# A change to a kernel

A Trainium2 kernel in raw Bass. Each change is traced through the code before it is run; then its result is given, and at the end why.

## The inputs

From the reference program:

~~~python
D_MODEL = 1024
BATCH = 1
SEQ = 512
DEPTH = 1
MEM_LEN = 256
HEAD_DIM = 64
ATTN_WIDTH = D_MODEL // 2
N_Q_HEADS = ATTN_WIDTH // HEAD_DIM
N_KV_HEADS = N_Q_HEADS // 4
Q_PER_KV = N_Q_HEADS // N_KV_HEADS
WINDOW = 128
BLOCK = 128
CONV_CH = D_MODEL // 4
CONV_WIDTH = 31
MEM_WIDTH = D_MODEL // 4
N_MEM_HEADS = MEM_WIDTH // HEAD_DIM
MIX_WIDTH = ATTN_WIDTH + CONV_CH + MEM_WIDTH
ROPE_THETA = 500000.0
ROPE_DIM = HEAD_DIM // 4
D_FF = 256 * math.ceil(8 * D_MODEL / 3 / 256)
EPS = 1e-6
Q_COLS = N_Q_HEADS * HEAD_DIM
KV_COLS = N_KV_HEADS * HEAD_DIM
GLU_COLS = 2 * CONV_CH
MQ_COLS = N_MEM_HEADS * HEAD_DIM
IN_COLS = Q_COLS + 2 * KV_COLS + GLU_COLS + MQ_COLS
SPLITS = [Q_COLS, Q_COLS + KV_COLS, Q_COLS + 2 * KV_COLS, Q_COLS + 2 * KV_COLS + GLU_COLS]
DEPTH_2 = 2
N_MIXERS = 2
N_HEADS = 16
N_KV_HEADS_2 = 4
GROUP = N_HEADS // N_KV_HEADS_2
IDX_HEADS = 8
IDX_DIM = 64
TOPK_MAX = 256
Q_BLOCK = 128
ROPE_THETA_2 = 10000.0
CONV_WIDTH_2 = 3
NORM_EPS = 1e-6
def setup_inputs(seed=0):
    out = dict(first_inputs(seed))
    for name, value in second_inputs(seed + 1).items():
        if name != "x":
            out[name + "_2"] = value
    return out
def setup_inputs(seed=0):
    import zlib
    import numpy as np
    out = dict(_drawn_inputs(seed))
    spreads = {}
    factors = {'g_q': 7.972,
     'g_k': 7.877,
     'sinks': 64.0,
     'b_dw': 3.859,
     'g_conv_ln': 2.918,
     'b_conv_ln': 8.0,
     'g_mem': 8.0,
     'g_mq': 8.0,
     'g_mk': 8.0,
     'norm1_g_2': 4.602,
     'norm2_g_2': 7.299,
     'attn_q_norm_g_2': 8.0,
     'attn_k_norm_g_2': 8.0,
     'idx_k_ln_g_2': 8.0,
     'idx_k_ln_b_2': 8.0}
    for name, (base, spread) in spreads.items():
        noise = np.random.default_rng([zlib.crc32(name.encode()), seed]).standard_normal(out[name].shape)
        drawn = base * np.exp(spread * noise) if base else spread * noise
        out[name] = __import__('jax').numpy.asarray(drawn.astype(out[name].dtype))
    for name, factor in factors.items():
        out[name] = (out[name] * factor).astype(out[name].dtype)
    return out
~~~

## The kernel

This version passes the check below. Parts that the changes do not touch are left out, as marked.

~~~python
from contextlib import ExitStack
import math
import numpy as np
import concourse.bass as bass
from concourse import mybir
ALU = mybir.AluOpType
ACT = mybir.ActivationFunctionType
F32 = mybir.dt.float32
F32R = mybir.dt.float32r
BF16 = mybir.dt.bfloat16
I32 = mybir.dt.int32
AX_X = mybir.AxisListType.X
P = 128
T = 512
D = 1024
KC = D // P
# ... lines 17 to 19 left out
TT = T // P
# ... lines 21 to 23 left out
RING = 4
LEAD = 3
WT = KC * P
DOWN_CUTS = (0, 6, 12, 17, 22)
UP_JOBS = 2 * FC
DOWN_JOBS = 4 * KC
# ... lines 30 to 49 stand in the diff
PAD_A = CONV_A - 1
PAD_B = CONV_B - 1
# ... lines 52 to 60 left out
PI_B = float(np.float32(np.round((TWO_PI - PI_A) * 2 ** 21) / 2 ** 21))
PI_C = float(np.float32(TWO_PI - PI_A - PI_B))
# ... lines 63 to 80 left out
    def at(self, key):
        assert self.keys[self.given] == key, (key, self.keys[self.given])
        self.given += 1
        return self.sem
def build(nc, A, out):
    ctx = ExitStack()
    with ctx:
# ... lines 88 to 136 left out
        ones = keep("ones", P)
        cols = keep("cols", NCOLS)
        modc = keep("modc", 2 * 6 * KC)
# ... lines 140 to 155 left out
        c_over = over[:, :, KC - 1, :]
        c_apart = ada_raw[:, 2 * T:4 * T].rearrange("p (s t) -> p s t", s=2)
        c_room = nc.dram_tensor("c_room", (P, 2 * T), F32).ap().rearrange("p (s t) -> p s t", s=2)
        ada_tile = (ada_raw[:, 0:2 * T].rearrange("p (s t) -> p s t", s=2), over[:, :, KC - 2, :], over[:, :, KC - 3, :])
        tab_one, tab_two, tab_sin, tab_cos = (ada_raw[:, n * T:(n + 1) * T] for n in range(4))
        def bank(n):
            return ps[:, n * T:(n + 1) * T]
        def chunk(t, k, width=T):
            return t[:, k * width:(k + 1) * width]
        def col(name, n=0, count=1):
            at = COLS[name][0] + n
            return cols[:, at:at + count]
# ... lines 168 to 174 left out
        TILES_A = ["g0", "a0", "kA", "g1", "a1", "vA", "qA0", "qA1", "qA2", "qA3", "mq0", "mq1",
                   "mk0", "mk1", "mv0", "mv1"]
        TILES_B = ["ki", "wi", "qi0", "qi1", "qi2", "qi3", "vB0", "vB1", "kB0", "kB1"] + [f"qB{t}" for t in range(8)]
        first_job, at = {}, 0
        for stage, count in (("ffn0", UP_JOBS + DOWN_JOBS), ("mixA", len(TILES_A)), ("outA", KC),
                             ("ffn1", UP_JOBS + DOWN_JOBS), ("mixB", len(TILES_B)), ("outB", KC),
                             ("ffn2", UP_JOBS + DOWN_JOBS), ("mixC", 3 * KC), ("outC", KC),
                             ("ffn3", UP_JOBS + DOWN_JOBS)):
# ... lines 183 to 217 left out
        ada_done = sem("ada_done")
# ... lines 219 to 243 left out
        RAW = {n: first_job[stage] for n, stage in enumerate(("ffn0", "mixA", "ffn1", "mixB", "ffn2", "mixC", "ffn3"))}
        RAW_PAIRS = {n: 2 if n == 0 else 1 for n in RAW}
# ... lines 246 to 253 stand in the diff
            same = [q for q in range(r) if ADA_SLOTS[q] == ADA_SLOTS[r]]
            return same[-1] if same else None
        def raw_halves(n):
            return (raw2_hi, raw2_lo) if n == 4 else (h_hi, h_lo)
        def shift_of(n):
            return modc[:, 3 * (n - 3) * KC:(3 * (n - 3) + 1) * KC]
        def shift_sum(n, s):
            return tmp[:, 3 * T + s * P:3 * T + s * P + (8 if n == 3 and s == 1 else P)]
# ... lines 262 to 271 left out
        HEADS = [t for t in TILES_A + TILES_B if has_norm(t) or has_rope(t)]
# ... lines 273 to 275 left out
        def step_of_rope(t):
            if t == "ki":
                return 6
            at = (TILES_A if t in TILES_A else TILES_B).index(t)
            return at + 4 if t[0] == "k" else at + 2
# ... lines 281 to 287 stand in the diff
        sq_read = Marks(sem("sq_read"), SQUARES)
        h_scaled = Marks(sem("h_scaled"), SCALED)
# ... lines 290 to 297 left out
        h_roped = Marks(sem("h_roped"), ROPES)
# ... lines 299 to 323 left out
        evac = Marks(sem("evac"), [t for t in TILES_A + TILES_B if is_token_major(t) or t == "ki" or t[0] == "g"])
# ... lines 325 to 406 left out
        TOP_EARLY = sum(before + between for before, between in TOPS_AT.values())
        TAPS_AT = {2: 3, 3: 3, 4: 6, 5: 6, 6: 5, 7: 6, 8: 3, 9: 5, 10: 5, 11: 4, 12: 3}
        LATE_TAPS = 2 * CONV_A - sum(TAPS_AT.values())
# ... lines 410 to 416 left out
        TAB = ["ang", "turns", "whole", "r1p", "r1", "r2p", "r2", "r3p", "r3", "clamp"]
        d_conv = Marks(sem("d_conv"), [(t, c) for c in range(2) for t in range(CONV_A)])
# ... lines 419 to 426 stand in the diff
                        ("tabB", "sin"), ("tabB", "abs"), ("tabB", "cos"), "stdB"])
        shift_acc = Marks(sem("shift_acc"), [(n, q, k) for n in SHIFTED for q in range(2) for k in range(KC)])
        g_misc = Marks(sem("g_misc"), [("tabA", s) for s in ["pos"] + TAB] + ["mem_sq", "mem_sum4", "mem_sum2", "mem_sum"] +
                       [("tabB", s) for s in ["pos"] + TAB])
        p_misc = Marks(sem("p_misc"), ["mem_total", "mem_spread", "conv_total", "conv_var", "conv_spread", "shift3", "ki_total", "shift4", "shift5", "shift6"])
# ... lines 432 to 446 left out
        def after(eng, marks, key):
            eng.wait_ge(marks.sem, marks.value[key])
# ... lines 449 to 469 left out
        def half_of(n, name):
            slot = {"A11": 0, "A12": 0, "S3": 1, "S2": 2, "S4": 2, "S1": 3, "A22": 3}[name]
            at = ((first_job[f"ffn{n}"] + slot) % RING) * WT
            return at + (HW if name in ("A12", "S4", "A22") else 0)
        def raw_half(n, u, which):
            slot = (unit_job(n, u) + which // 2) % RING
# ... lines 476 to 511 left out
        def _(sp):
            def load(first, i, step, src):
                slot, width = first % RING, src.shape[-1]
                sp.wait_ge(w_lo_done, i * step + (first + 1))
                sp.dma_start(w_raw[:, slot * WT:slot * WT + width], src).then_inc(w_in[slot], 16)
# ... lines 517 to 550 left out
            def swap_halves(t):
# ... lines 552 to 564 left out
                for head in range(0, P, HD):
                    for to, of in ((head, head + half), (head + half, head)):
                        sp.dma_start(turned(t)[to:to + half, :], straight(t)[of:of + half, :]).then_inc(rot_sem(t)[0], 16)
# ... lines 568 to 593 left out
        def _(pool):
            def c_again(stage):
                pool.wait_ge(c_stored, 16)
                pool.wait_ge(ada_done, ADA_FIRST[stage])
                pool.dma_start(c_row(stage), c_room).then_inc(c_in, 16)
            def ada_load(r):
                slot = ADA_SLOTS[r]
                if ada_before(r) is not None:
                    pool.wait_ge(ada_done, ada_before(r) + 1)
                pool.dma_start(ada_tile[slot], A["ada_w"][r].rearrange("p (s t) -> p s t", s=2)).then_inc(ada_in[slot], 16)
            def ada_rows(n):
                stage = f"ffn{n}"
                pool.wait_ge(job_done, first_job[stage] + UP_JOBS + RING)
                if n == 0:
                    pool.dma_start(c_over, A["c_row"].rearrange("p (s t) -> p s t", s=2)).then_inc(c_in, 16)
                else:
                    c_again(stage)
                placed = False
                for r in range(ADA_FIRST[stage], ADA_FIRST[stage] + ADA_COUNT[stage]):
# ... lines 613 to 615 left out
                            after(pool, a_misc, (("tabA", "tabB")[n], "cos"))
                    ada_load(r)
# ... lines 618 to 628 stand in the diff
                pool.wait_ge(w_hi_done, first + 1)
                pool.wait_ge(w_lo_done, first + RING)
                for half in range(2):
                    at = slot * WT + half * WT // 2
                    low = pool.tensor_tensor(w_lo[:, at:at + WT // 2], w_raw[:, at:at + WT // 2],
                                             f32(w_hi[:, at:at + WT // 2]), ALU.subtract)
                low.then_inc(w_lo_done, 1)
            def tables(which, positions, freq, turn):
                pool.wait_ge(hid_done, (turn - 1) * FC + 12)
                if turn == 2:
                    after(pool, h_roped, "qA3")
                    pool.wait_ge(ada_done, ADA_FIRST["ffn1"])
# ... lines 641 to 652 left out
                pool.tensor_scalar(tab_two, tab_one, 1.0 / TWO_PI, ROUNDER, ALU.mult, ALU.add).then_inc(did("turns"), 1)
# ... lines 654 to 662 left out
            tables("tabA", "positions", col("freq_a"), 1)
            ada_rows(0)
            for j in range(LEAD):
                split(first_job["mixA"] + j)
# ... lines 667 to 671 left out
            def halve_memory(part, done, before):
                after(pool, g_misc, before)
# ... lines 674 to 683 stand in the diff
                    pool.tensor_tensor(qA[:, :], memx[:, :], memx[:, :], ALU.mult).then_inc(g_misc.at("mem_sq"), 1)
                    halve_memory(4, "mem_sum4", "mem_sq")
# ... lines 686 to 688 left out
                if j == 11:
                    after(pool, a_misc, "mem_hi")
# ... lines 691 to 698 stand in the diff
                        after(pool, g_kept, group)
                        to, _ = group_places(True, group)
                        high, _ = group_places(False, group)
                        kept = kept_turned(group).rearrange("p (k t) -> p k t", k=2)
                        pool.tensor_tensor(to, kept, f32(high), ALU.subtract).then_inc(g_low.at(group), 1)
# ... lines 704 to 720 stand in the diff
                    after(pool, i_sum, (1, 5))
                if j == 11:
                    after(pool, i_sum, (2, 1))
# ... lines 724 to 734 stand in the diff
                for n, ((s_hi, s_lo), (m_hi, m_lo)) in enumerate(pairs):
                    if ready:
# ... lines 737 to 739 left out
                    mm = pe.matmul(dest, s_lo, m_hi, start=False, stop=last and n == len(pairs) - 1)
# ... lines 741 to 748 left out
            def norm_total(n):
                pe.wait_ge(ss_done, (KC + 1) * (n + 1))
                for b in range(TT):
                    mm = pe.matmul(bank(6)[:, b:b + 1], ssum[:, b * P:(b + 1) * P], ones[:, 0:1], start=True, stop=True)
                mm.then_inc(total_done, 1)
            def idle(count):
                for _ in range(count):
                    pe.matmul(bank(7)[:, 0:P], ones[:, :], ones[:, :], start=True, stop=True)
            def norm_spread(n):
                if n == 0:
                    pe.wait_ge(identity_in, 16)
                pe.wait_ge(rstd_done, n + 1)
                for b in range(TT):
# ... lines 762 to 776 stand in the diff
                    for k in range(KC):
                        pe.wait_ge(raw_lo_done, n * KC + k + 1)
# ... lines 779 to 784 left out
                        if k < KC - 1 and last:
                            mm.then_inc(raw_read, 1)
                        if (pair, k) == TOTAL_AT.get(n):
# ... lines 788 to 793 stand in the diff
                hid_hi, hid_lo, _, t_hi, t_lo, _, _ = places(n)
                def up(i, first=False, normed_first=None):
# ... lines 796 to 1017 left out
            def pair_score(pair, q_of, k_of, ident, mask):
# ... lines 1019 to 1021 left out
                to = scores_of(pair, n)
# ... lines 1023 to 1047 left out
            def pair_values(pair, pT, width, values_of):
# ... lines 1049 to 1054 left out
                for half in range(2):
                    at = (2 * (X % 2) + half) * width
                    slot = 2 * (X % 2) + half
# ... lines 1058 to 1080 left out
            def betweenA(m, part):
# ... lines 1082 to 1087 left out
                if part == 0 and m == 6:
# ... lines 1089 to 1092 left out
                    mm.then_inc(p_misc.at("mem_total"), 1)
                if part == 1 and m == 7:
# ... lines 1095 to 1099 left out
                    mm.then_inc(p_misc.at("mem_spread"), 1)
# ... lines 1101 to 1103 left out
            def sumsA(u):
                if u == LATE_TAPS + 2:
# ... lines 1106 to 1108 left out
                    mm.then_inc(p_misc.at("conv_total"), 1)
                if u == LATE_TAPS + 9:
# ... lines 1111 to 1113 left out
                    mm.then_inc(p_misc.at("conv_var"), 1)
                if u == len(PAIRS_A) + 2:
# ... lines 1116 to 1121 left out
                    mm.then_inc(p_misc.at("conv_spread"), 1)
# ... lines 1123 to 1171 left out
            def betweenB(m, part):
# ... lines 1173 to 1176 left out
                if part == 0 and m == 3:
                    after(pe, evac, "ki")
                    pe.matmul(bank(6), matsB[:, P:2 * P], kraw[:, :], start=True, stop=True)\
                        .then_inc(p_misc.at("ki_total"), 1)
# ... lines 1181 to 1191 left out
                tile_job(TILES_B, "mixB", m, 3, betweenB)
# ... lines 1193 to 1234 left out
        def _(act):
            def split(first, i, step, width=WT):
                slot = first % RING
                cut = slice(slot * WT, slot * WT + width)
                act.wait_ge(w_in[slot], i * (16 * step // RING) + 16 * (first // RING + 1))
                act.wait_ge(job_done, i * step + (first + 1))
                act.activation(w_hi[:, cut], w_raw[:, cut], ACT.Copy).then_inc(w_hi_done, 1)
# ... lines 1242 to 1283 left out
            def ffn(n, shift, next_gain=None):
# ... lines 1285 to 1346 left out
                def second_high_of(u, i, which):
                    act.wait_ge(w_sum_done, i * 8 + (4 * nth_unit(n, u) + W_SUM[("S4", "S1")[which]]))
                    act.wait_ge(job_done, i * 4 + (unit_job(n, u - 1) + 1 + which + RING))
                    at, slot = half_of(n, ("S2", "S1")[which]), (unit_job(n, u) + which) % RING
                    act.activation(w_hi[:, at:at + WT], w_raw[:, slot * WT:(slot + 1) * WT], ACT.Copy).then_inc(w_hi_done, 1)
# ... lines 1352 to 1388 left out
                def early_down(s):
                    job, m = J + UP_JOBS + s, nth_unit(n, FC - 1)
                    slot = job % RING
                    act.wait_ge(w_in[slot], 16 * (job // RING + 1))
# ... lines 1393 to 1420 left out
                def down(i, last, by_parts=False, first=False, ends=False):
                    for s in range(8):
# ... lines 1423 to 1426 left out
                        if first and s == 3 and n == 0:
                            act.wait_ge(c_in, 16)
                            act.activation(c_over, c_over, ACT.Silu).then_inc(c_ready, 1)
# ... lines 1430 to 1499 left out
            def query_std(which, count):
                mine = [QUERIES[which == "B"].index(t) for t in TURNED_SQUARES if t[1] == which]
                first, last = 2 * TT * mine[0], 2 * TT * (mine[-1] + 1)
# ... lines 1503 to 1533 left out
            def group_high(group):
                after(act, o_turned, group)
                to, of = group_places(False, group)
                act.activation(to, of, ACT.Copy).then_inc(g_hi.at(group), 1)
# ... lines 1538 to 1556 left out
            act.activation(sink8[:, :], col("sinks", 0, 8), ACT.Copy).then_inc(a_misc.at("sink8"), 1)
# ... lines 1558 to 1687 left out
            ffn(2, modc[:, 3 * KC:4 * KC], geff[:, 2 * KC:3 * KC])
            norm(5, modc[:, 6 * KC:7 * KC])
            J = first_job["mixC"]
            for i in range(2):
                for q in range(12):
# ... lines 1693 to 1695 left out
                    if (i, q) == (0, 0):
                        after(act, d_misc, "c_scaled")
# ... lines 1698 to 1700 left out
                        act.wait_ge(z_done, i * 4 + (l + 1))
                        act.activation(chunk(c_sb, l % 2), bank(q % 4), ACT.Copy).then_inc(c_done, 1)
# ... lines 1703 to 1708 stand in the diff
        @block.vector
        def _(dve):
            def split(first, i=0, step=4, width=WT):
                slot = first % RING
                cut = slice(slot * WT, slot * WT + width)
                dve.wait_ge(w_hi_done, i * step + (first + 1))
                dve.tensor_tensor(w_lo[:, cut], w_raw[:, cut], f32(w_hi[:, cut]), ALU.subtract).then_inc(w_lo_done, 1)
            def lead(first, i=0, step=4):
                if first + LEAD < JOBS or step > 4:
                    split(first + LEAD, i, step)
            def sum_x(r, j, parity):
                dve.wait_ge(sq_done, j + (8 * r + 1))
                dve.wait_ge(ss_done, j + ((KC + 1) * r + 1))
                dve.tensor_tensor(ssum[:, :], ssum[:, :], chunk(tmp, parity), ALU.add).then_inc(ss_done, 1)
# ... lines 1723 to 1736 left out
            def shift_through(n, q):
                job, acc = RAW[n] + q, shift_sum(n, q)
                width, at = acc.shape[-1], (job % RING) * WT
                dve.wait_ge(w_hi_done, job + 1)
                for k in range(KC):
                    w = w_raw[:, at + k * width:at + (k + 1) * width]
                    if k == 0:
                        dve.tensor_scalar(acc, w, shift_of(n)[:, 0:1], None, ALU.mult).then_inc(shift_acc.at((n, q, k)), 1)
                    else:
                        after(dve, shift_acc, (n, q, k - 1))
                        dve.scalar_tensor_tensor(acc, w, shift_of(n)[:, k:k + 1], acc, ALU.mult, ALU.add)\
                            .then_inc(shift_acc.at((n, q, k)), 1)
            def norm(n, gain, shift):
# ... lines 1750 to 1767 left out
                for k in range(KC + 1):
# ... lines 1769 to 1777 left out
                    if k:
                        dve.wait_ge(h_hi_done, KC * n + k)
                        dve.scalar_tensor_tensor(chunk(h_lo, k - 1), fresh(n, k - 1, ring), shift[:, k - 1:k],
                                                 f32(chunk(h_hi, k - 1)), ALU.add, ALU.subtract)\
# ... lines 1782 to 1785 left out
                if n in SHIFTED:
                    after(dve, p_misc, f"shift{n}")
                    for s in range(2):
                        width = shift_sum(n, s).shape[-1]
                        copied = dve.tensor_copy(shift_out(n, s)[0:width, :],
                                                 bank(7)[0:width, 8 + 2 * (n - 3) + s:9 + 2 * (n - 3) + s])
                    copied.then_inc(d_misc.at(f"shift{n}"), 1)
                if n % 2 == 0 and n // 2 in SEVEN:
                    dve.tensor_tensor(shift_gap[:, :], shift[:, 0:KC // 2], shift[:, KC // 2:KC], ALU.subtract)\
# ... lines 1795 to 1801 stand in the diff
                at = ADA_FIRST[stage] + r
                slot = ADA_SLOTS[at]
                dve.wait_ge(ada_in[slot], 16 * (ada_used(at) + 1))
                if stage == "ffn0":
# ... lines 1806 to 1813 stand in the diff
                hid_hi, hid_lo, hid_whole, t_hi, t_lo, t_sum, h_whole = places(n)
                def hidden_low(i, u):
# ... lines 1816 to 1819 left out
                def up(i, first=False):
                    for s in range(4):
# ... lines 1822 to 1835 left out
                        elif raw:
# ... lines 1837 to 1844 left out
                            else:
                                after(dve, d_misc, f"shift{2 * n}")
                                dve.scalar_tensor_tensor(chunk(tmp, 2 + u), chunk(tmp, 2 + u), shift_out(2 * n, 1),
                                                         chunk(tmp, u), ALU.add, ALU.mult).then_inc(hid_done, 1)
# ... lines 1849 to 1856 left out
                def t_sums(k):
# ... lines 1858 to 1863 left out
                    dve.scalar_tensor_tensor(t_room(t_sum, k, 2), near[:, high], shift_gap[:, k:k + 1], far[:, high],
                                             ALU.add, ALU.subtract).then_inc(t_sum_done, 1)
                    dve.wait_ge(t_sum_done, first + 1)
                    dve.scalar_tensor_tensor(t_room(t_sum, k, 1), far[:, high], up_shift, t_room(t_sum, k, 0),
                                             ALU.add, ALU.subtract).then_inc(t_sum_done, 1)
                    dve.wait_ge(t_sum_done, first + 3)
                    dve.scalar_tensor_tensor(t_room(t_sum, k, 3), far[:, low], up_shift, t_room(t_sum, k, 1),
                                             ALU.add, ALU.subtract).then_inc(t_sum_done, 1)
# ... lines 1872 to 1875 left out
                def third_sum(u, i):
# ... lines 1877 to 1880 left out
                    dve.tensor_tensor(sum_room(n), raw_half(n, u, 0), raw_half(n, u, 2), ALU.add).then_inc(w_sum_done, 1)
                def first_sum(u, i):
                    dve.wait_ge(w_sum_done, i * 8 + (4 * nth_unit(n, u) + W_SUM["S3"]))
                    dve.tensor_tensor(raw_half(n, u, 2), raw_half(n, u, 2), raw_half(n, u, 3), ALU.add).then_inc(w_sum_done, 1)
                def second_sum(u, i):
                    dve.wait_ge(first_lo_done, i * 2 + (nth_unit(n, u) + 1))
                    dve.wait_ge(w_sum_done, i * 8 + (4 * nth_unit(n, u) + W_SUM["S1"]))
                    dve.tensor_tensor(raw_half(n, u, 0), raw_half(n, u, 0), raw_half(n, u, 2), ALU.add).then_inc(w_sum_done, 1)
                def fourth_sum(u, i):
                    dve.wait_ge(w_sum_done, i * 8 + (4 * nth_unit(n, u) + W_SUM["S2"]))
                    dve.tensor_tensor(raw_half(n, u, 1), raw_half(n, u, 1), raw_half(n, u, 0), ALU.add).then_inc(w_sum_done, 1)
                def first_low_of(u, i):
                    at, slot = half_of(n, "A11"), unit_job(n, u) % RING
# ... lines 1894 to 1901 left out
                def second_low_of(u, i, which):
                    at, slot = half_of(n, ("S2", "S1")[which]), (unit_job(n, u) + which) % RING
# ... lines 1904 to 1913 left out
                def raw_both():
# ... lines 1915 to 1918 left out
                    else:
                        after(dve, d_misc, f"shift{2 * n}")
                        dve.scalar_tensor_tensor(chunk(hid_whole, 0), chunk(tmp, 2), shift_out(2 * n, 1), chunk(tmp, 0),
                                                 ALU.add, ALU.mult).then_inc(hid_done, 1)
# ... lines 1923 to 1929 left out
                def unit(i, e, last=False):
# ... lines 1931 to 1945 left out
                    dve.tensor_tensor(unit_bank(u, "e"), kept_part(u, "S3"), kept_part(u, "S1"), ALU.add).then_inc(up_sum_done, 1)
# ... lines 1947 to 1952 left out
                    dve.tensor_tensor(both, both, gate_banks(u), ALU.add).then_inc(gate_sum_done, 1)
# ... lines 1954 to 1964 left out
                def units():
# ... lines 1966 to 1995 left out
                    unit(UNITS // 2 - 1, 1, last=True)
                def down(i, last, by_parts=False, rows=(0,) * 8):
                    for s in range(8):
                        for r in range(sum(rows[:s]), sum(rows[:s + 1])):
                            ada_row(f"ffn{n}", sum(map(sum, ADA_AT[f"ffn{n}"][:i])) + r)
                        if last and s == 6:
                            if n == 0:
                                gains(0, "n1_0", 1)
# ... lines 2004 to 2014 stand in the diff
                                whole_low(u)
# ... lines 2016 to 2020 left out
                        if s % 4 == 3 and not by_parts:
                            t = s // 4
                            update_x(2 * n + 1, i * 2 + t, 4 + t, gates, J + UP_JOBS + s, i, 8)
                            if n < 3:
# ... lines 2025 to 2031 stand in the diff
                else:
# ... lines 2033 to 2039 left out
                if n < 3:
                    clear_sum(2 * n + 1)
                    for i in range(KC // 2):
                        down(i, i == KC // 2 - 1, by_parts=i == 0 and n in SEVEN, rows=ADA_AT[f"ffn{n}"][i])
# ... lines 2044 to 2048 left out
            def project(stage, r, gates, next_gain):
                J = first_job[stage]
                clear_sum(r)
                for i in range(KC // 4):
                    for s in range(4):
                        if stage == "outC" or i * 4 + s + LEAD >= KC:
                            if i * 4 + s + LEAD == KC:
                                dve.wait_ge(w_lo_done, J + KC + RING)
                            if r >= 4 and i * 4 + s + LEAD in (KC, KC + 1):
# ... lines 2058 to 2071 stand in the diff
                lead(J + 3, KC // 4 - 1)
            def ones_beside(v, count):
# ... lines 2074 to 2081 left out
            def head_norm(t, dest):
                W = M if t[:2] == "mk" else T
                after(dve, h_spread, t)
                if t == "ki":
                    dve.scalar_tensor_tensor(dest, dest, col("ln_g"), bank(5), ALU.mult, ALU.mult)\
                        .then_inc(d_misc.at("ki_g"), 1)
                    after(dve, d_misc, "ki_g")
                    dve.tensor_scalar(dest, dest, col("ln_b"), None, ALU.add).then_inc(h_normed.at(t), 1)
# ... lines 2090 to 2092 left out
            def head_rope(t, rop, dest):
# ... lines 2094 to 2100 left out
                dve.tensor_tensor(dest, chunk(rop, 0), chunk(rop, 1), ALU.add).then_inc(h_roped.at(t), 1)
# ... lines 2102 to 2110 left out
            def pair_max(pair, qns):
                n, q = keys_of(pair), query_column(pair)
                top_, shift = small2(0, pair), small2(1, pair)
# ... lines 2114 to 2124 left out
                if pair[0] != "win":
                    dve.tensor_tensor(shift, top_, qns[:, q:q + 2], ALU.mult).then_inc(u_negmax.at(pair), 1)
# ... lines 2127 to 2132 left out
                dve.scalar_tensor_tensor(shift, sink, -1.0, top_, ALU.mult, ALU.min).then_inc(u_negmax.at(pair), 1)
# ... lines 2134 to 2136 left out
            def keep_turned(pair, pT, width):
                X = PAIRS.index(pair)
# ... lines 2139 to 2159 left out
            def group_low(group):
                after(dve, g_hi, group)
                to, of = group_places(True, group)
                high, _ = group_places(False, group)
                dve.tensor_tensor(to, of, f32(high), ALU.subtract).then_inc(g_lo.at(group), 1)
# ... lines 2165 to 2173 left out
            dve.memset(ones[:, :], 1.0).then_inc(job_done, RING)
# ... lines 2175 to 2205 left out
            def conv_tap(t, c):
                src = glu[:, c * (PAD_A + T) + t:c * (PAD_A + T) + t + T]
                w = col("w_dw", c * CONV_A + t)
                if t == 0:
                    after(dve, glu_done, f"a{c}")
                    dve.tensor_scalar(bank(2 + c), src, w, col("b_dw", c), ALU.mult, ALU.add).then_inc(d_conv.at((t, c)), 1)
                else:
                    after(dve, d_conv, (t - 1, c))
                    dve.scalar_tensor_tensor(chunk(conv, c) if t >= LEAVES_BANK[c] else bank(2 + c), src, w,
                                             chunk(conv, c) if t > LEAVES_BANK[c] else bank(2 + c),
                                             ALU.mult, ALU.add).then_inc(d_conv.at((t, c)), 1)
# ... lines 2217 to 2259 left out
            def conv_part(u):
                if 1 <= u <= LATE_TAPS:
                    conv_tap(CONV_A - LATE_TAPS - 1 + u, 1)
                if u in (LATE_TAPS + 4, LATE_TAPS + 5):
                    after(dve, p_misc, "conv_total")
                    for c in [u - LATE_TAPS - 4]:
                        dve.scalar_tensor_tensor(chunk(conv, c), bank(5), -1.0 / (2 * P), chunk(conv, c), ALU.mult,
                                                 ALU.add).then_inc(d_misc.at(f"ctr{c}"), 1)
                if u == LATE_TAPS + 7:
                    after(dve, a_misc, "conv_sq1")
                    dve.tensor_tensor(chunk(hsA, 0), chunk(hsA, 0), chunk(hsA, 1), ALU.add).then_inc(d_misc.at("conv_sqs"), 1)
                if u == 26:
                    after(dve, a_misc, "conv_std")
                    dve.reciprocal(hrA[:, 64 + 32:64 + 32 + TT], hrA[:, 32:32 + TT]).then_inc(d_misc.at("conv_rstd"), 1)
# ... lines 2274 to 2290 left out
            dve.tensor_tensor(kraw[:, :], bank(0), ssum[:, :], ALU.mult).then_inc(d_misc.at("ki_scaled"), 1)
            dve.tensor_tensor(relu[0:8, 0:T], bank(1)[0:8, :], ssum[0:8, :], ALU.mult).then_inc(d_misc.at("wi_scaled"), 1)
            def index_sum(b, h):
# ... lines 2294 to 2301 left out
                else:
                    after(dve, i_sum, (b, h - 1))
                    dve.scalar_tensor_tensor(s, r, w, s, ALU.mult, ALU.add).then_inc(i_sum.at((b, h)), 1)
# ... lines 2305 to 2320 left out
            ones_beside(vB, 4 * TT).then_inc(d_misc.at("onesB"), 1)
            narrow("B", matsB, ident16B, mask16B)
            done = 0
            for m in range(2, len(TILES_B) + 1):
                if m == 2:
                    after(dve, p_misc, "ki_total")
                    dve.scalar_tensor_tensor(kraw[:, :], bank(6), -1.0 / HD, kraw[:, :], ALU.mult, ALU.add)\
                        .then_inc(d_misc.at("ki_ctr"), 1)
# ... lines 2329 to 2347 left out
            def topB(u):
                if u == 1:
                    head_rope("qB7", ropB, chunk(qB, 7))
                at = TOP_EARLY + sum(n for v, n in TOPS_IN_PAIRS.items() if v < u)
                for b, r in ROUND_LIST[at:at + TOPS_IN_PAIRS.get(u, 0)]:
                    take_top(b, r)
            query_inverse("B", 8 * len(QUERIES[1]), qscB, qnsB)
            attention(PAIRS_B, qnsB, pTB, T, osbB, topB)
            after(dve, d_misc, "geff1")
            project("outB", 4, modc[:, 2 * KC:3 * KC], geff[:, KC:2 * KC])
            ffn(2, geff[:, KC:2 * KC], modc[:, 3 * KC:4 * KC], modc[:, 5 * KC:6 * KC], geff[:, 2 * KC:3 * KC])
            norm(5, geff[:, 2 * KC:3 * KC], modc[:, 6 * KC:7 * KC])
            for l in range(2):
                dve.memset(zc[:, l * (PAD_B + T):l * (PAD_B + T) + PAD_B], 0.0)
            J = first_job["mixC"]
            for i in range(2):
# ... lines 2364 to 2369 stand in the diff
                        dve.tensor_tensor(zc[:, PAD_B:PAD_B + T], bank(1), ssum[:, :], ALU.mult)\
                            .then_inc(d_misc.at("z_scaled"), 1)
# ... lines 2372 to 2374 left out
                    if role == 1:
# ... lines 2376 to 2379 left out
                        if (i, q) == (0, 1):
                            after(dve, d_misc, "z_scaled")
                            dve.scalar_tensor_tensor(z, z, shift_out(5, 1), chunk(c_sb, 0), ALU.add, ALU.mult).then_inc(z_done, 1)
# ... lines 2383 to 2385 left out
                        for t in range(CONV_B):
# ... lines 2387 to 2391 left out
                            else:
                                dve.wait_ge(tap_done, i * 12 + (3 * l + t + 4))
                                dve.scalar_tensor_tensor(y, z, w, y, ALU.mult, ALU.add).then_inc(tap_done, 1)
# ... lines 2395 to 2431 left out
def layout(v):
# ... lines 2433 to 2465 left out
    w = np.concatenate([ug[:, :P], ua[:, :P], k, ug[:, P:], ua[:, P:], vv, q, mq, g["w_mem_kv"][0]], axis=1)
    a["w_mix"] = tiles(w)
    w = g["w_out"][0]
    a["w_out"] = tiles(np.concatenate([heads_apart(w[:512], 0, order), w[512:]], axis=0))
    w = g["attn_w_in_2"][0]
    q, k, vv, qi, ki, wi = np.split(w, [1024, 1280, 1536, 2048, 2112], axis=1)
    order = [h for pair in range(2) for r in range(4) for h in (8 * pair + r, 8 * pair + 4 + r)]
    q = heads_apart(q, 1, order)
    main = tiles(np.concatenate([ki, ki, qi, vv, k, q], axis=1))
    wt = np.zeros((1, P, WT), np.float32)
    wt[:, :, :KC * 8] = tiles(wi, 8)
    a["w_mix_b"] = np.concatenate([main[0:1], wt, main[1:]], axis=0)
    a["w_out_b"] = tiles(heads_apart(g["attn_w_out_2"][0], 0, order))
    b_gate, c_gate, uu = (tiles(t) for t in np.split(g["conv_w_in_2"][0], 3, axis=1))
# ... lines 2480 to 2486 stand in the diff
    import concourse.bacc as bacc
    from concourse.bass_utils import run_bass_kernel_spmd
    arrays = layout(inputs)
    nc = bacc.Bacc("TRN2", target_bir_lowering=False, num_devices=1)
    aps = {n: nc.dram_tensor(f"in_{n}", a.shape, mybir.dt.from_np(a.dtype), kind="ExternalInput").ap()
# ... lines 2492 to 2496 left out
    return np.ascontiguousarray(got.reshape(D, T).T).reshape(1, T, D)
~~~

## The check

Each version is built for the chip and then run in the instruction-level simulator with its race detector on. The run must end, and the outputs must be finite and agree with the reference within bounds. A version can fail by a data race, a semaphore race, a deadlock, NaN or inf, wrong values, a read of memory that it has not written, or a refusal by the build. The simulator fills memory that was never written with NaN and refuses most reads of bytes that still belong to an earlier tile.

## Change 1, to the kernel above

~~~diff
--- before.py
+++ after.py
@@ -30,20 +30,20 @@
 ADA_ROWS = 2 * 6 * KC
 ADA_AT = {
     "ffn0": ((0, 0, 0, 0, 1, 1, 1, 1), (1, 2, 1, 1, 2, 1, 2, 1), (1, 2, 1, 1, 2, 1, 2, 1), (1, 1, 1, 1, 0, 0, 0, 0)),
-    "outA": ((1, 1, 1, 1, 1, 1, 1, 1),),
-    "ffn1": ((0, 0, 0, 0, 1, 1, 1, 1), (1, 1, 1, 1, 1, 1, 1, 1), (1, 1, 1, 1, 1, 1, 1, 1), (1, 1, 0, 0, 0, 0, 0, 0)),
-    "outB": ((1, 1, 1, 1, 1, 0, 0, 0),),
+    "ffn1": ((0, 0, 0, 0, 1, 1, 1, 1), (1, 1, 1, 1, 1, 2, 1, 1), (1, 1, 1, 1, 1, 2, 1, 1), (1, 1, 0, 0, 0, 0, 0, 0)),
     "ffn2": ((0, 0, 0, 0, 1, 1, 1, 1), (1, 2, 1, 1, 1, 2, 1, 1), (1, 2, 1, 1, 1, 2, 1, 1), (1, 1, 0, 0, 0, 0, 0, 0)),
-    "outC": ((1, 1, 1, 1, 1, 0, 0, 0),),
+    "mixC": ((1, 0, 1) * 5 + (1, 0, 1, 1, 0, 1, 1, 0, 0),),
 }
 ADA_STAGES = list(ADA_AT)
 ADA_COUNT = {stage: sum(map(sum, at)) for stage, at in ADA_AT.items()}
 ADA_FIRST = {stage: sum(ADA_COUNT[t] for t in ADA_STAGES[:n]) for n, stage in enumerate(ADA_STAGES)}
 def ada_slots(stage):
-    if stage[:3] == "out":
+    if stage == "mixC":
         return (0,) * ADA_COUNT[stage]
     late = sum(ADA_AT[stage][3])
     return ((1, 2, 0) * 32)[:ADA_COUNT[stage] - late] + (1, 0, 1, 0)[:late]
+ADA_GROUPS = (0, 1, 4, 7, 2, 3, 5, 6, 8, 10, 9, 11)
+ADA_ORDER = [g * KC + k for g in ADA_GROUPS for k in range(KC)]
 ADA_SLOTS = sum((ada_slots(stage) for stage in ADA_STAGES), ())
 CONV_A = 31
 CONV_B = 3
@@ -246,8 +246,9 @@
         TOTAL_AT = {n: (0, 1) if n else (0, KC - 2) for n in RAW}
         SPREAD_AT = {n: (0, 2) if n else (1, 0) for n in RAW}
         SHIFTED = range(3, 7)
+        LEADS = (1, 2)
         def c_row(stage):
-            return c_apart if stage[:3] == "out" else c_over
+            return c_apart if stage == "mixC" else c_over
         def ada_used(r):
             return ADA_SLOTS[:r].count(ADA_SLOTS[r])
         def ada_before(r):
@@ -281,7 +282,6 @@
         def ropes_at(tiles, m):
             due = [t for t in tiles if has_rope(t) and step_of_rope(t) == m]
             return sorted(due, key=lambda t: t[0] != "k")
-        ROPES_A = [t for m in range(len(TILES_A) + 4) for t in ropes_at(TILES_A, m)]
         ROPES = [t for tiles in (TILES_A, TILES_B) for m in range(len(tiles) + 4) for t in ropes_at(tiles, m)]
         RINGED = [t for t in HEADS if has_rope(t) and t[0] == "q"]
         h_sq = Marks(sem("h_sq"), SQUARES)
@@ -419,8 +419,8 @@
         d_misc = Marks(sem("d_misc"),
                        ["geff0", "g0_scaled", "a0_scaled", "onesA", "ident16A", "mask16A", "mem_rstd"] +
                        [("mem", k) for k in range(KC)] +
-                       ["qinvA", "qscA", "qnsA", "ctr0", "ctr1", "conv_sqs", "conv_rstd", "conv_n0", "conv_n1", "geff1", "shift3", "ki_scaled", "wi_scaled", "onesB", "ident16B", "mask16B", "ki_ctr", "ki_g",
-                        "qinvB", "qscB", "qnsB", "geff2", "shift4", "geff3", "shift5", "c_scaled", "z_scaled", "shift6"])
+                       ["qinvA", "qscA", "qnsA", "ctr0", "ctr1", "conv_sqs", "conv_rstd", "conv_n0", "conv_n1", "geff1", "geff2", "shift3", "ki_scaled", "wi_scaled", "onesB", "ident16B", "mask16B", "ki_ctr", "ki_g",
+                        "qinvB", "qscB", "qnsB", "shift4", "geff3", "shift5", "c_scaled", "z_scaled", "shift6"])
         a_misc = Marks(sem("a_misc"),
                        ["sink8", ("tabA", "sin"), ("tabA", "abs"), ("tabA", "cos"), "mem_std", "mem_hi", "stdA",
                         "conv_sq0", "conv_sq1", "conv_std", "conv_y0", "conv_y1",
@@ -618,11 +618,6 @@
                     if n == 0 and r == 2:
                         pool.wait_ge(c_ready, 1)
                         pool.dma_start(c_room, c_over).then_inc(c_stored, 16)
-            def ada_beside(stage, tile):
-                if tile == 0:
-                    c_again(stage)
-                if tile < ADA_COUNT[stage]:
-                    ada_load(ADA_FIRST[stage] + tile)
             pool.wait_ge(raw_lo_done, KC)
             def split(first):
                 slot = first % RING
@@ -674,10 +669,6 @@
                 pool.tensor_tensor(qA[:, 0:part * M], qA[:, 0:part * M], qA[:, part * M:2 * part * M], ALU.add)\
                     .then_inc(g_misc.at(done), 1)
             for j in range(LEAD, len(TILES_A) + KC):
-                if j == len(TILES_A):
-                    after(pool, h_roped, ROPES_A[-1])
-                if j - len(TILES_A) - LEAD + 1 >= 0:
-                    ada_beside("outA", j - len(TILES_A) - LEAD + 1)
                 split(first_job["mixA"] + j)
                 if j == 5:
                     pool.wait_ge(stage_in, 32)
@@ -691,8 +682,6 @@
                     for k in range(4):
                         low = pool.tensor_tensor(chunk(mh_lo, k), chunk(memx, k), f32(chunk(mh_hi, k)), ALU.subtract)
                     low.then_inc(mem_low, 1)
-            for tile in range(KC - LEAD + 1, KC):
-                ada_beside("outA", tile)
             def turned_lows():
                 for group in GROUPS:
                     if low_by_pool(group):
@@ -704,17 +693,11 @@
             after(pool, h_roped, "qA3")
             tables("tabB", "positions_2", col("freq_b"), 2)
             ada_rows(1)
-            for j in range(LEAD):
-                split(first_job["mixB"] + j)
             pool.wait_ge(x_done, 32)
             pool.dma_start(matsB[:, :], A["mats"]).then_inc(stage_in, 16)
             for j in range(LEAD, len(TILES_B) + KC):
                 if j == len(TILES_B) + LEAD:
-                    after(pool, h_roped, "qB7")
-                    ada_beside("outB", 0)
                     turned_lows()
-                if j - len(TILES_B) - LEAD + 1 > 0:
-                    ada_beside("outB", j - len(TILES_B) - LEAD + 1)
                 if j == 9:
                     after(pool, h_roped, "qi3")
                 if j == 10:
@@ -724,11 +707,11 @@
                 if 15 <= j <= 20:
                     after(pool, h_roped, f"qB{j - 15}")
                 split(first_job["mixB"] + j)
-            for tile in range(KC - LEAD + 1, KC):
-                ada_beside("outB", tile)
+            after(pool, h_roped, "qB7")
             ada_rows(2)
-            for tile in range(KC):
-                ada_beside("outC", tile)
+            c_again("mixC")
+            for r in range(ADA_COUNT["mixC"]):
+                ada_load(ADA_FIRST["mixC"] + r)
         @block.tensor
         def _(pe):
             def product(ready, dest, pairs, first, last):
@@ -762,15 +745,15 @@
                     mm = pe.matmul(bank(6)[:, b * P:(b + 1) * P], token_rstd[:, b:b + 1].to_broadcast([P, P]), identity[:, :],
                                    start=True, stop=True)
                 mm.then_inc(spread_done, 1)
+            def shift_total(n):
+                after(pe, shift_acc, (n, 1, KC - 1))
+                for s in range(2):
+                    acc = shift_sum(n, s)
+                    mm = pe.matmul(bank(7)[0:acc.shape[-1], 8 + 2 * (n - 3) + s:9 + 2 * (n - 3) + s], acc, ones[:, 0:1],
+                                   start=True, stop=True)
+                mm.then_inc(p_misc.at(f"shift{n}"), 1)
             def first_two(js, n, pairs=1):
                 hi, lo = raw_halves(n)
-                if n in SHIFTED:
-                    after(pe, shift_acc, (n, 1, KC - 1))
-                    for s in range(2):
-                        acc = shift_sum(n, s)
-                        mm = pe.matmul(bank(7)[0:acc.shape[-1], 8 + 2 * (n - 3) + s:9 + 2 * (n - 3) + s], acc, ones[:, 0:1],
-                                       start=True, stop=True)
-                    mm.then_inc(p_misc.at(f"shift{n}"), 1)
                 for pair in range(pairs):
                     last = pair == pairs - 1
                     take(js + 2 * pair + 1)
@@ -788,6 +771,8 @@
                             norm_total(n)
                         if (pair, k) == SPREAD_AT.get(n):
                             norm_spread(n)
+                        if n in SHIFTED and (pair, k) == (0, KC - 2):
+                            shift_total(n)
             def ffn(n):
                 J = first_job[f"ffn{n}"]
                 N = 2 * n
@@ -1703,6 +1688,7 @@
                     if role == 2:
                         act.wait_ge(y_done, i * 4 + (l + 3))
                         act.activation(y_hi[:, bass.ds(i * (4 * T) + l * T, T)], chunk(tap, l % 2), ACT.Copy).then_inc(y_hi_done, 1)
+            act.wait_ge(ada_done, ADA_ROWS)
             after(act, d_misc, "geff3")
             project("outC", 6, geff[:, 3 * KC:4 * KC])
             ffn(3, modc[:, 9 * KC:10 * KC])
@@ -1795,7 +1781,7 @@
                         .then_inc(shift_gap_done, 1)
                     dve.wait_ge(shift_gap_done, SEVEN.index(n // 2) + 1)
             def gains(n, g, scale_at):
-                dve.wait_ge(ada_done, (scale_at + 1) * KC)
+                dve.wait_ge(ada_done, (ADA_GROUPS.index(scale_at) + 1) * KC)
                 dve.scalar_tensor_tensor(geff[:, n * KC:(n + 1) * KC], modc[:, scale_at * KC:(scale_at + 1) * KC], 1.0,
                                          col(g, 0, KC), ALU.add, ALU.mult).then_inc(d_misc.at(f"geff{n}"), 1)
             def ada_row(stage, r):
@@ -1806,8 +1792,9 @@
                     dve.wait_ge(c_ready, 1)
                 else:
                     dve.wait_ge(c_in, 16 * (ADA_STAGES.index(stage) + 1))
-                dve.tensor_tensor_reduce(ada_tile[slot], ada_tile[slot], c_row(stage), 1.0, col("ada_b", at), ALU.mult, ALU.add,
-                                         modc[:, at:at + 1]).then_inc(ada_done, 1)
+                to = ADA_ORDER[at]
+                dve.tensor_tensor_reduce(ada_tile[slot], ada_tile[slot], c_row(stage), 1.0, col("ada_b", to), ALU.mult, ALU.add,
+                                         modc[:, to:to + 1]).then_inc(ada_done, 1)
             def ffn(n, gain, shift, gates, next_gain=None):
                 norm(2 * n, gain, shift)
                 J = first_job[f"ffn{n}"]
@@ -2004,11 +1991,12 @@
                                 dve.wait_ge(c_stored, 16)
                             elif n == 1:
                                 gains(1, "n2_0", 4)
+                                gains(2, "n1_1", 7)
                             elif n == 2:
                                 gains(3, "n2_1", 10)
                         if last and n in (1, 2) and 8 - LEAD <= s < 10 - LEAD:
                             shift_through(2 * n + 1, s - (8 - LEAD))
-                        if not (last and (n != 2 and s >= 8 - LEAD or s == 7)):
+                        if not (last and (n not in LEADS and s >= 8 - LEAD or s == 7)):
                             split(J + UP_JOBS + s + LEAD, i, 8, down_width(s, by_parts, last))
                         if by_parts and s < 4:
                             for u in range(6 + 4 * s, 10 + 4 * s):
@@ -2025,7 +2013,7 @@
                                 sum_x(2 * n + 1, i * 2 + t, t)
                             if next_gain is not None:
                                 raw_low(2 * n + 1, i * 2 + t, next_gain)
-                        if last and n == 2 and s == 7:
+                        if last and n in LEADS and s == 7:
                             split(J + UP_JOBS + s + LEAD, i, 8)
                 if n in SEVEN:
                     units()
@@ -2058,14 +2046,10 @@
                                 shift_through(r, i * 4 + s + LEAD - KC)
                             if i * 4 + s < KC - 1:
                                 lead(J + s, i)
-                        for q in range(ADA_AT[stage][0][i * 4 + s]):
-                            ada_row(stage, sum(ADA_AT[stage][0][:i * 4 + s]) + q)
-                        if stage == "outB" and i * 4 + s == 6:
-                            gains(2, "n1_1", 7)
                         if stage == "outB" and i * 4 + s == 0:
-                            dve.wait_ge(ada_done, 3 * KC)
+                            dve.wait_ge(ada_done, 5 * KC)
                         if stage == "outC" and i * 4 + s == 0:
-                            dve.wait_ge(ada_done, 9 * KC)
+                            dve.wait_ge(ada_done, ADA_ROWS)
                         update_x(r, i * 4 + s, s, gates, J + s, i, 4)
                         sum_x(r, i * 4 + s, s % 2)
                         raw_low(r, i * 4 + s, next_gain)
@@ -2364,6 +2348,9 @@
                 for q in range(12):
                     if i or q:
                         lead(J + q, i, 12)
+                    tile = 12 * i + q
+                    for r in range(sum(ADA_AT["mixC"][0][:tile]), sum(ADA_AT["mixC"][0][:tile + 1])):
+                        ada_row("mixC", r)
                     if (i, q) == (0, 0):
                         dve.wait_ge(job_done, J + 2 + RING)
                         dve.tensor_tensor(chunk(c_sb, 0), bank(0), ssum[:, :], ALU.mult).then_inc(d_misc.at("c_scaled"), 1)
@@ -2480,7 +2467,7 @@
     a["w_mix_c"] = np.ascontiguousarray(np.stack([c_gate, uu, b_gate], axis=1)).reshape(3 * KC, P, WT)
     a["w_out_c"] = tiles(g["conv_w_out_2"][0])
     ada = [np.asarray(g["ada_w_2"][l]).T for l in range(2)]
-    a["ada_w"] = np.ascontiguousarray(np.concatenate(ada, axis=0)).reshape(ADA_ROWS, P, D)
+    a["ada_w"] = np.ascontiguousarray(np.concatenate(ada, axis=0).reshape(ADA_ROWS, P, D)[ADA_ORDER])
     a["c_row"] = np.ascontiguousarray(np.broadcast_to(g["c_2"].reshape(1, D), (P, D)))
     return a
 def kernel(**inputs):
~~~

### Trace

**1. The diff in order.**
- ADA_AT: stages outA, outB and outC go. ffn1 grows and mixC arrives with one tuple of per-tile counts. `ada_slots` gives mixC slot 0 only. ADA_GROUPS and ADA_ORDER permute the modulation rows.
- `LEADS = (1, 2)`; `c_row` gives c_apart for mixC. ROPES_A goes.
- d_misc: "geff2" moves to just after "geff1".
- Pool: `ada_beside` and its calls go, the three mixB lead splits go, the wait on "qB7" moves, and a mixC load loop is added.
- PE: the shift sums (bank 7, p_misc) move into `shift_total`, called at (pair, k) = (0, KC-2).
- ACT: `act.wait_ge(ada_done, ADA_ROWS)` is added before outC.
- DVE: the `gains` threshold uses the group's place. `ada_row` writes `modc[:, to:to + 1]`. gains(2) moves into ffn1. `split` covers n = 1. Rows leave `project` for the mixC loop. The outB wait becomes 5*KC and the outC wait ADA_ROWS.
- Host: `ada_w` is permuted by ADA_ORDER.

**2. Row totals.** KC = 1024 // 128 = 8, so `ADA_ROWS = 2 * 6 * KC` is 96. The old table sums as follows: ffn0 4 + 11 + 11 + 4 = 30, outA 8, ffn1 4 + 8 + 8 + 2 = 22, outB 5, ffn2 4 + 10 + 10 + 2 = 26, outC 5. That is 96.
The new table has ffn0 30, ffn1 4 + 9 + 9 + 2 = 24, and ffn2 26, so mixC starts at 80 and needs 16. Its tuple is `(1, 0, 1) * 5 + (1, 0, 1, 1, 0, 1, 1, 0, 0)`. The first part is 15 entries with 10 ones. The second is 9 entries: 1, 0, 1, 1, 0, 1, 1, 0, 0, with ones at places 0, 2, 3, 5 and 6, which is 5. The length is 24 = 3*KC, but the sum is 15. Is the total 95? 30 + 24 + 26 + 15 = 95, one below ADA_ROWS.

**3. What increments ada_done.** The printed increment is `.then_inc(ada_done, 1)` in `ada_row`, one per row. The mixC loop runs tile = 12*i + q from 0 to 23. Tile 0 gives r = 0, tile 1 none, and tile 2 gives r = 1. Tile 14 gives r = 9 and tile 15 gives r = 10. Tile 17 gives 11, tile 18 gives 12, tile 20 gives 13, tile 21 gives 14, and tiles 22 and 23 give none. The last `at` is 80 + 14 = 94, so ada_done ends at 95. Pool's loop `for r in range(ADA_COUNT["mixC"])` also loads 15 rows, so no load is left to supply a 96th. `project` no longer calls `ada_row`.

**4. What waits for 96.** After mixC, ACT meets `act.wait_ge(ada_done, ADA_ROWS)` before `project("outC", ...)`. DVE meets `if stage == "outC" and i * 4 + s == 0: dve.wait_ge(ada_done, ADA_ROWS)` at the first tile of outC. Both want 96. Could a later row supply it? ffn3 is absent from ADA_AT, the printed n < 3 branch is the one using `rows=ADA_AT[...]`, and DVE, the engine that would run it, is itself stopped in outC. The wait is therefore not met on any schedule. Row 95, modc column ADA_ORDER[95] = 11*8 + 7 = 95, would also stay unwritten, but its use as an ffn3 gate lies behind the wait.

**5. Does anything fail earlier: thresholds and permutation.** The place of group 4 is 2, so gains(1) waits 24, and group 7 at place 3 waits 32. ffn1 has done 54 rows by its last pass at s = 1, before gains at s = 6. The place of group 10 is 9, so gains(3) waits 80, reached in ffn2's last pass. Group 1 waits 16, within ffn0's 30. outB's gate is group 2 at place 4, covered by 40. Each row reads bias column `to` and writes modc column `to`, and the host indexes with ADA_ORDER, so the values match.

**6. mixB lead splits.** In ffn1's last pass i = 3 with step 8, s = 5 names job J + UP_JOBS + 24 + 5 + 3 = J + UP_JOBS + 32, which is mixB's first; s = 6 and 7 give the next two. DVE thus does the three that Pool dropped. Pool's next split starts at j = LEAD behind `pool.wait_ge(w_lo_done, first + RING)`, so it comes after them, and there is one increment each. shift_through(3, 0) and (3, 1) run at s = 5 and 6 before the split that frees their slot.

**7. Shift inputs.** shift_of(3) is group 0 (rows 0–7). shift_of(4) is group 3, rows 40–47, done in ffn1 among rows 30–53. The printed outB wait is 40, which names fewer rows. DVE itself wrote them long before, and it then waits on its own later d_misc and i_sum marks throughout mixB. The Trainium skill's vector page warns that a following instruction can read stale data without a semaphore; here many instructions and self-waits stand between, so this is a weak suspicion.

**8. Condition vector and slots.** c_in waits are 16 times the stage index plus one: ffn1 32, ffn2 48, mixC 64. Pool issues one 16-count load per stage, so mixC's reaches 64. `c_again("mixC")` waits ada_done 80, so earlier row readers are done before c_apart (ada_raw columns 2T to 4T) is overwritten, and slot 0 takes columns 0 to 2T. Each later mixC load waits for its predecessor through `ada_before`.

**9. PE move and the qB7 wait.** `shift_total` needs shift_acc (n, 1, 7), produced by DVE before the lead split finishes. DVE reads bank 7 only after p_misc "shift{n}", in `norm`, and the spread matmuls at (0, 2) come earlier in PE order, so the needed order is kept. The "qB7" wait now precedes ada_rows(2). `turned_lows` has its own `after(pool, g_kept, group)`. d_misc order geff1, geff2, shift3 agrees with gains(1), gains(2) at s = 6 and then norm(3).

**10. Weighing.** The certain fault is the count: 95 increments against two waits for 96. No printed line asserts the total, so a build refusal on that ground cannot be inferred. The group 3 ordering is only a possibility. The forecast is a hang of ACT and DVE at the entry to outC, with the other engines stopping behind them.

Verdict before the run: it deadlocks (chance of passing: 3 in 100).

### Result

The version deadlocked.

~~~text
DeadlockException: Deadlock detected!
simulate(): machine quiescent with 41 timeline(s) still parked — deadlock:
  core 0 I-10381: parked on SemWait { wait: SyncWait { sync_type: semaphore, id: 142, ant_name: Some("ada_done"), wait_mode: sem_ge_imm, wait_value: Some(96), wait_reg: None }, receive_overhead_ns: 4 }
  core 0 I-14057: parked on SemWait { wait: SyncWait { sync_type: semaphore, id: 114, ant_name: Some("w_hi_done"), wait_mode: sem_ge_imm, wait_value: Some(306), wait_reg: None }, receive_overhead_ns: 7 }
  core 0 I-14613: parked on SemWait { wait: SyncWait { sync_type: semaphore, id: 96, ant_name: Some("barrier_Pool_Activation_PE_DVE_SP_gather"), wait_mode: sem_ge_imm, wait_value: Some(4), wait_reg: None }, receive_overhead_ns: 8 }
  core 0 I-14648: parked on SemWait { wait: SyncWait { sync_type: semaphore, id: 115, ant_name: Some("w_lo_done"), wait_mode: sem_ge_reg, wait_value: None, wait_reg: Some("SP_tmp_655") }, receive_overhead_ns: 0 }
  core 0 I-6973: parked on SemWait { wait: SyncWait { sync_type: semaphore, id: 115, ant_name: Some("w_lo_done"), wait_mode: sem_ge_reg, wait_value: None, wait_reg: Some("PE_tmp_6970") }, receive_overhead_ns: 29 }
[cut]
~~~

## Trying a fix

Steps 2 to 4 found it: the `mixC` tuple sums to 15. In the message, cut at its end, I-10381 is parked on `ada_done` wanting 96, likely ACT's added wait. The `w_hi_done` 306 wait, likely DVE's `lead` ahead of its own 96 wait, follows.

~~~diff
--- before.py
+++ after.py
@@ -33,5 +33,5 @@
     "ffn1": ((0, 0, 0, 0, 1, 1, 1, 1), (1, 1, 1, 1, 1, 2, 1, 1), (1, 1, 1, 1, 1, 2, 1, 1), (1, 1, 0, 0, 0, 0, 0, 0)),
     "ffn2": ((0, 0, 0, 0, 1, 1, 1, 1), (1, 2, 1, 1, 1, 2, 1, 1), (1, 2, 1, 1, 1, 2, 1, 1), (1, 1, 0, 0, 0, 0, 0, 0)),
-    "mixC": ((1, 0, 1) * 5 + (1, 0, 1, 1, 0, 1, 1, 0, 0),),
+    "mixC": ((1, 0, 1) * KC,),
 }
 ADA_STAGES = list(ADA_AT)
~~~

The tuple keeps 24 entries and now holds 16 ones, so 30 + 24 + 26 + 16 = 96. Pool loads row 95 into slot 0 after row 94, and DVE reduces it at tile 23, before either wait for 96. Slots and `c_in` counts follow from the table. The remaining risk is a race or a late use of `ada_raw` in outC or ffn3 that the deadlock hid; the old outC stage used the same places, which makes this small. Chance of passing: 93 in 100.

The patched version passed the check.

The pass confirms that the short table was the fault and that no further one stops this check; the patched version was not run on a chip. The patch cures it: the sixteenth row is now loaded and reduced, and no wait or part of the change is given up.

## Why change 1 failed

The rule: a wait for at least a fixed count is met only if the program holds increments that add up to that count and can run without passing the wait. `ADA_ROWS` is fixed by `2 * 6 * KC`, while the increments come from `ADA_AT`, and no printed line compares them. The old six stages summed to 96, and no printed wait of that kernel asked for all 96; both waits for 96 come with the change.

A chip would be harmed too: the Trainium skill's page "Debugging Trainium Hangs" names unsatisfiable semaphore waits as a cause.

The trace in hindsight. The forecast was right, and steps 2 to 4 decided it.

One detail of step 4 is off: it has DVE meet its wait for 96 "at the first tile of outC". There `lead(J + s, i)` comes first and waits on `w_hi_done`, so DVE likely stopped before that wait. ACT's own outC splits are left out.

The run got past the build, so nothing there refuses the short total. Step 7's weak suspicion about group 3 can be closed: row 53 goes to slot 0, its load waits for row 50, and DVE waits for that load. Rows 40–47 are therefore done before outB, although its wait names only 40. The patched version passed with those lines unchanged.

To carry over. When a schedule table of per-step counts is rewritten beside waits for a fixed total, sum every entry of the table and compare it with that total.
